# A change to a kernel

A Trainium2 kernel in raw Bass. Each change is traced through the code before it is run; then its result is given, and at the end why.

## The inputs

From the reference program:

~~~python
D_MODEL = 2048
BATCH = 1
SEQ = 256
DEPTH = 1
PLE_DIM = 256
CHUNK = 128
SGU_GROUPS = 8
SGU_GROUP_DIM = 128
SGU_WIDTH = SGU_GROUPS * SGU_GROUP_DIM
SB_HEADS = 8
SB_HEAD_DIM = 128
SB_WIDTH = SB_HEADS * SB_HEAD_DIM
Q_BLOCK = 128
FFN_HIDDEN = ((8 * D_MODEL + 3 * 256 - 1) // (3 * 256)) * 256
EPS = 1e-6
IN_COLS = 2 * SGU_WIDTH + 3 * SB_WIDTH + 2 * D_MODEL
N_MEM = 256
D_MIX = D_MODEL
D_CONV = 3 * D_MIX // 8
D_POOL = 3 * D_MIX // 8
D_XATT = D_MIX // 4
CONV_HEAD_DIM = 128
CONV_HEADS = D_CONV // CONV_HEAD_DIM
CONV_WIDTH = 3
POOL_WINDOWS = (2, 4, 8, 16)
POOL_GROUPS = len(POOL_WINDOWS)
POOL_GROUP_DIM = D_POOL // POOL_GROUPS
XATT_HEADS = 4
XATT_HEAD_DIM = D_XATT // XATT_HEADS
D_FF = ((8 * D_MODEL // 3 + 255) // 256) * 256
FFN_CONV_WIDTH = 3
D_IN = 3 * D_CONV + D_POOL + D_XATT
_drawn_inputs = setup_inputs
def setup_inputs(seed=0):
    out = dict(first_inputs(seed))
    for name, value in second_inputs(seed + 1).items():
        if name != "x":
            out[name + "_2"] = value
    return out
def setup_inputs(seed=0):
    import zlib
    import numpy as np
    out = dict(_drawn_inputs(seed))
    spreads = {}
    factors = {'sgu_norm_g': 4.246,
     'q_norm_g': 6.023,
     'k_norm_g': 6.213,
     'ple_norm_g': 6.022,
     'g_mem_2': 8.0,
     'pool_scale_2': 8.798,
     'ffn_conv_b_2': 26.861,
     'g_ffn_2': 5.13}
    for name, (base, spread) in spreads.items():
        noise = np.random.default_rng([zlib.crc32(name.encode()), seed]).standard_normal(out[name].shape)
        drawn = base * np.exp(spread * noise) if base else spread * noise
        out[name] = __import__('jax').numpy.asarray(drawn.astype(out[name].dtype))
    for name, factor in factors.items():
        out[name] = (out[name] * factor).astype(out[name].dtype)
    return out
~~~

## The kernel

This version passes the check below. Parts that the changes do not touch are left out, as marked.

~~~python
from contextlib import ExitStack
import numpy as np
import concourse.bass as bass
from concourse import mybir
P = 128
T = 256
D = 2048
FF = 5632
KF = FF // P
EPS = 1e-6
RAW = 4
RING = 4
WARM = 16
G = 1024
ALU = mybir.AluOpType
ACT = mybir.ActivationFunctionType
F32 = mybir.dt.float32
FR = mybir.dt.float32r
AX_X = mybir.AxisListType.X
GAINS = (
    ("attn", 16), ("gq", 1), ("gk", 1), ("sgu", 8), ("ffn", 16), ("ple", 16), ("mix", 16), ("mem", 16),
    ("ffn2", 16), ("conv", 18), ("pscale", 6), ("fconv", 264), ("fbias", 88),
    ("inv", 6), ("m4", 6), ("m8", 6), ("m16", 6), ("inv16", 96),
)
COL = {}
for _name, _n in GAINS:
# ... lines 27 to 33 stand in the diff
        self.n = 0
        self.ops = []
        self.waited = {}
    def wait(self, tokens):
        for token in tokens:
            if token is None:
                continue
            if isinstance(token, list):
                self.wait(token)
                continue
            sem, value = token
            if self.waited.get(sem.name, 0) < value:
                self.waited[sem.name] = value
                self.ops.append(lambda e, s=sem, v=value: e.wait_ge(s, v))
    def do(self, fn, *tokens):
        self.wait(tokens)
        self.n += 1
        self.ops.append(lambda e: fn(e).then_inc(self.sem, 1))
        return (self.sem, self.n)
    def plain(self, fn, *tokens):
        self.wait(tokens)
        self.ops.append(fn)
# ... lines 56 to 58 left out
class Loads:
# ... lines 60 to 62 left out
    def load(self, sem, dst, src, *tokens):
        self.count[sem.name] = self.count.get(sem.name, 0) + 16
        self.queue.plain(lambda e: e.dma_start(dst, src).then_inc(sem, 16), *tokens)
        return (sem, self.count[sem.name])
# ... lines 67 to 71 left out
class Chunk:
    def __init__(self, kind, after):
        self.kind = kind
        self.after = after
        self.drained = []
        self.last = None
        self.done = None
def two_block_kernel(nc, t, out):
    with ExitStack() as ctx:
# ... lines 81 to 91 left out
        o_wh = reserve(RING * 4096)
        o_wl = reserve(RING * 4096)
# ... lines 94 to 106 left out
        wh = view("wh", [P, RING, G], o_wh, FR)
        wl = view("wl", [P, RING, G], o_wl, FR)
        X = view("X", [P, 2, D], o_x)
# ... lines 110 to 117 left out
        Y = view("Y", [P, 1024], o_y)
        Z = view("Z", [P, 1024], o_z)
        YF = Y.rearrange("p (c t) -> p c t", c=4)
        YQ = Y.rearrange("p (q g c j) -> p q g c j", q=4, g=2, c=4)
        ZT = Z.rearrange("p (g c j) -> p c g j", g=8, c=4)
        ZA = Z.rearrange("p (g a e) -> p g a e", g=2, a=4)
        TA = tmp[:, 0:1024]
        ST = TA.rearrange("p (b c) -> p b c", b=2)
# ... lines 126 to 151 left out
        K = 1024
# ... lines 153 to 183 left out
        rows2 = view("rows2", [P, 2, 512], o_b + 84 * K)
# ... lines 185 to 192 left out
        act = Queue(sem("s_act"))
        dve = Queue(sem("s_dve"))
        gp = Queue(sem("s_gp"))
        loads = Loads(sp)
# ... lines 197 to 200 left out
        def at(step, fn):
            todo.setdefault(step, []).append(fn)
        def gemm_chunk(src, kind, operand, order, after=None, index=0, bank=None, between=()):
            chunk = Chunk(kind, after)
            if bank is None:
                chunk.before = chunks[-2] if len(chunks) > 1 else None
                chunk.bank = 2 * (len(chunks) % 2)
                chunks.append(chunk)
# ... lines 209 to 211 left out
            for i, k0 in enumerate(order):
                for fn in (f for j, f in between if j == i):
                    fn()
                granules.append((chunk, src[index, i], operand, k0, i == 0, i == len(order) - 1))
            chunk.last = len(granules) - 1
            if after is not None:
                at(chunk.last + RING, lambda s=chunk.last + RING: after(s, chunk))
# ... lines 219 to 224 left out
        def fold(sq, first, *tokens):
            k = dve.do(lambda e: e.tensor_tensor(sq[:, 0:512], sq[:, 0:512], sq[:, 512:1024], ALU.add), *tokens)
# ... lines 227 to 236 left out
        def norm_end(step, norm):
# ... lines 238 to 245 left out
            at(step, root)
            at(step + 1, invert)
        def squares(n, tok, norm):
            for b in range(2):
                norm["sq"] = act.do(lambda e, b=b: e.activation(TB[:, 512 * b:512 * b + 512],
                                                                X[:, b, 512 * n:512 * n + 512], ACT.Square,
# ... lines 252 to 260 left out
        def inverse(r, v, w, *tokens):
            return newton(r, v, w, dve.do(lambda e: e.reciprocal(r, r), *tokens))
        def newton(r, v, w, *tokens):
            k = dve.do(lambda e: e.scalar_tensor_tensor(w, r, -0.5, r, ALU.mult, ALU.mult), *tokens)
            k = dve.do(lambda e: e.tensor_tensor(w, w, v, ALU.mult), k)
            return dve.do(lambda e: e.scalar_tensor_tensor(r, w, 1.5, r, ALU.add, ALU.mult), k)
        def spread(step, j, src, src_tok, gname, dest, free, norm, gap=4):
            got = {}
            def first():
                got["hi"] = []
                for c in range(4 * j, 4 * j + 4):
                    got["hi"].append(act.do(lambda e, c=c: e.activation(dest.hi[:, c, :], src[:, c, :], ACT.Copy,
                                                                        scale=gain(gname, c)), src_tok(), free()))
                got["sq"] = act.do(lambda e: e.activation(TB, src[:, 4 * j:4 * j + 4, :].rearrange("p k t -> p (k t)"),
                                                          ACT.Square), part_tok.get("tb"))
            def second():
                for i, c in enumerate(range(4 * j, 4 * j + 4)):
                    dest.ready[c] = dve.do(lambda e, c=c: e.scalar_tensor_tensor(
                        dest.lo[:, c, :], src[:, c, :], gain(gname, c), dest.hi[:, c, :].bitcast(F32),
                        ALU.mult, ALU.subtract), got["hi"][i])
                got["part"] = part_tok["tb"] = fold(TB, j == 0, got["sq"])
            def third():
                norm_sum(got["part"], norm)
            at(step, first)
            at(step + 1, second)
            if j == 3:
                at(step + gap, third)
                norm_end(step + gap, norm)
        part_tok = {}
        def stage_rows(chunk, dst, scale, *tokens):
            tok = [act.do(lambda e, b=b: e.activation(dst[:, b, :], banks(chunk)[b], ACT.Copy, scale=scale[:, b:b + 1]),
                          chunk.done, *tokens) for b in range(2)]
# ... lines 293 to 312 stand in the diff
        def unfold(s, n, tok, gname, dest, free, norm):
# ... lines 314 to 320 stand in the diff
                    hi = act.do(lambda e, c=c, i=i: e.activation(tiles(dest.hi[:, c:c + 1, :]), ZT[:, i:i + 1],
                                                                 ACT.Copy, scale=gain(gname, c)), g["t"], free())
                    dest.ready[c] = dve.do(lambda e, c=c, i=i: e.scalar_tensor_tensor(
                        tiles(dest.lo[:, c:c + 1, :]), ZT[:, i:i + 1], gain(gname, c),
# ... lines 325 to 331 stand in the diff
        def residual(gname, dest, norm, free, n):
            def after(s, chunk):
                tok = [dve.do(lambda e, b=b: e.tensor_tensor(
                    X[:, b, 512 * n:512 * n + 512], banks(chunk)[b], X[:, b, 512 * n:512 * n + 512], ALU.add),
                    chunk.done, got_mats["x"]) for b in range(2)]
                chunk.drained = list(tok)
                unfold(s, n, tok, gname, dest, free, norm)
            return after
        st_tok = {}
        norm1 = {"rt": RT}
        norm2 = {"rt": RT}
        norm3 = {"rt": RT}
        norm4 = {"rt": RT}
        normm = {"rt": RTM}
        norm5 = {"rt": RT}
        norm6 = {"rt": RT}
        LSET = "natural_log_exp_and_others"
        act.plain(lambda e: e.preload_act_table_set("gelu_apprx_tanh_and_others"))
# ... lines 350 to 354 left out
        t_attn = loads.load(s_attn, cst[:, 0:16], t["cst"][:, 0:16])
        t_x = []
        def load_x(j):
            t_x.append(loads.load(s_in[j], XT[:, 2 * j:2 * j + 2, :], t["xt"][:, 2 * j:2 * j + 2, :]))
# ... lines 359 to 396 left out
        def after_vsgu(n):
            def after(s, chunk):
# ... lines 399 to 402 left out
                def z():
                    for b in range(2):
                        tok.append(act.do(lambda e, b=b: e.activation(VS[:, b, sl], banks(chunk)[b],
                                                                      ACT.Gelu_apprx_tanh, scale=RT[:, b:b + 1]),
                                          chunk.done, norm1["tok"]))
                    chunk.drained = list(tok)
# ... lines 409 to 422 left out
                    for b in range(2):
                        v = VS[:, b, sl].rearrange("p (g c) -> p g c", c=P)
                        vs_tok[n] = dve.do(lambda e, b=b, v=v: e.tensor_tensor(
                            v, v, ss[:, 4 * b:4 * b + 4].unsqueeze(2).broadcast_to([P, 4, P]), ALU.mult), g["r"], tok)
                at(s + 1, a)
                at(s + 2, b)
                at(s + 3, c)
                at(s + 4, d)
            return after
        vs_tok = {}
        u_tok = {}
        def after_u(n):
            def after(s, chunk):
                rows = rows1[n]
                g = {}
                def a():
                    g["u"] = [act.do(lambda e, b=b: e.activation(rows[:, b, :], banks(chunk)[b], ACT.Gelu_apprx_tanh,
                                                                 scale=RT[:, b:b + 1]), chunk.done, norm1["tok"])
# ... lines 441 to 453 stand in the diff
            loads.load(s_misc, WS[:], t["ws"])
            loads.load(s_misc, tri[:], t["tri"])
            got_mats["ident"] = loads.load(s_ident, ident[:], t["ident"])
            got_mats["ws"] = loads.load(s_misc, BS[:], t["bs"].partition_broadcast(P))
        def mask_ws():
            got_mats["wsm"] = dve.do(lambda e: e.tensor_tensor(WS[:], WS[:], tri[:].unsqueeze(1).broadcast_to([P, 8, P]),
                                                               ALU.mult), got_mats["ws"])
        at(20, mask_ws)
        bank_free = {4: None, 5: None, 6: None, 7: None}
        def sgu_pair(step, q):
            bk = 6 + q % 2
            g = {}
            def a():
                for i in range(2):
                    for b in range(2):
                        gg = 2 * q + i
                        g["mm"] = pe.do(lambda e, i=i, b=b, gg=gg: e.matmul(
                            ps[:, bk, i * T + b * P:i * T + b * P + P], VS[:, b, gg * P:(gg + 1) * P], WS[:, gg, :],
                            start=True, stop=True), vs_tok[q // 2], got_mats["wsm"], bank_free[bk])
            def b():
                g["y"] = []
                for i in range(2):
# ... lines 476 to 481 left out
                    g["y"].append(dve.do(lambda e, i=i, gg=gg: e.tensor_tensor(U[:, gg, :], U[:, gg, :],
# ... lines 483 to 490 left out
            at(step, a)
            at(step + 1, b)
            at(step + 2, c)
            at(step + 3, d)
        def after_qk(dst, g_ap, n):
            def after(s, chunk):
                rows = rows1[n]
                g = {}
                def a():
                    g["sq"] = [act.do(lambda e, b=b: e.activation(TB[:, 512 * b:512 * b + 512], banks(chunk)[b],
                                                                  ACT.Square, scale=RT[:, b:b + 1]),
                                      chunk.done, part_tok["tb"]) for b in range(2)]
                def b():
                    k = dve.do(lambda e: e.tensor_reduce(HS, TB.rearrange("p (g c) -> p g c", c=P), AX_X, ALU.add), g["sq"])
                    part_tok["tb"] = k
                    g["s"] = dve.do(lambda e: e.tensor_scalar(HV, HS, 1.0 / P, EPS, ALU.mult, ALU.add), k)
                def c():
                    g["v"] = act.do(lambda e: e.activation(HR, HV, ACT.Sqrt), g["s"])
                def d():
                    k = inverse(HR, HV, HW, g["v"])
                    k = dve.do(lambda e: e.tensor_tensor(
                        HR.rearrange("p (b h) -> p b h", b=2), HR.rearrange("p (b h) -> p b h", b=2),
                        RT.unsqueeze(2).broadcast_to([P, 2, 4]), ALU.mult), k)
                    g["r"] = [dve.do(lambda e, b=b: e.tensor_tensor(
                        rows[:, b, :].rearrange("p (h c) -> p h c", c=P), banks(chunk)[b].rearrange("p (h c) -> p h c", c=P),
                        HR[:, 4 * b:4 * b + 4].unsqueeze(2).broadcast_to([P, 4, P]), ALU.mult), k, rows_tok[n])
# ... lines 517 to 523 stand in the diff
                                                                scale=g_ap), g["t"], got_mats["gq"])
                    qk_tok.append(turned["z"])
                a()
                at(s + 1, b)
# ... lines 528 to 534 stand in the diff
        def after_va(n):
            def after(s, chunk):
                sl = slice(512 * n, 512 * n + 512)
                tok = [act.do(lambda e, b=b: e.activation(VA[:, b, sl], banks(chunk)[b], ACT.Copy,
                                                          scale=RT[:, b:b + 1]), chunk.done) for b in range(2)]
                chunk.drained = list(tok)
                va_tok.extend(tok)
            return after
        sg_tok = {}
        def after_gate(n):
            def after(s, chunk):
                chunk.drained = sg_tok[n] = [act.do(lambda e, b=b: e.activation(
                    SG[:, n, b, :], banks(chunk)[b], ACT.Sigmoid, scale=RT[:, b:b + 1]), chunk.done,
                    vs_tok[1], u_tok[1], rows_tok[1]) for b in range(2)]
            return after
        for n in range(2):
            gemm_chunk(t["w_in"], "N", h1, pairs16, after_vsgu(n), n)
        for n in range(2):
# ... lines 553 to 562 left out
        attention_from = len(granules) + RING + 1
# ... lines 564 to 566 left out
        def head(step, h):
# ... lines 568 to 595 left out
            def f3():
                pe.wait([g["lo"], bank_free[5]])
                for dst, m, src in ((slice(0, T), 1, slice(0, T)), (slice(P, T), 0, slice(T, 384)),
                                    (slice(T, 384), 1, slice(T, 384))):
                    for x in (TH, TL):
                        g["t"] = pe.do(lambda e, dst=dst, m=m, src=src, x=x: e.matmul(
                            ps[:, 5, dst], mats_r[:, m, :], x[:, src], start=x is TH and dst.start != P,
# ... lines 603 to 621 left out
                bank_free[6] = yb.ready[h]
            for i, f in zip((0, 1, 3, 4, 5, 7, 8, 9, 10, 12, 13), (f0, f1, f2, f2a, f2b, f3, f4, f5, f6, f7, f8)):
                at(step + i, f)
        head_tok = {}
        for h in range(8):
            head(attention_from + 7 * h, h)
        def after_ua(n):
            def after(s, chunk):
                chunk.drained = ua_tok[n] = [dve.do(lambda e, b=b: e.tensor_tensor(
                    SG[:, n, b, :], banks(chunk)[b], SG[:, n, b, :], ALU.mult), chunk.done, sg_tok[n]) for b in range(2)]
            return after
        ua_tok = {}
        def after_ub(n):
            def after(s, chunk):
                tok = [dve.do(lambda e, b=b: e.tensor_tensor(ST[:, b, :], banks(chunk)[b], SG[:, 4 + n, b, :], ALU.mult),
                              chunk.done, sg_tok[4 + n], head_tok[("o", 7)], head_tok["lt"], st_tok.get("free"))
                       for b in range(2)]
                chunk.drained = list(tok)
# ... lines 640 to 646 stand in the diff
                    lo = dve.do(lambda e: e.tensor_tensor(
                        tiles(merged.lo[:, 4 * n:4 * n + 4, :]), ZT,
                        tiles(merged.hi[:, 4 * n:4 * n + 4, :]).bitcast(F32), ALU.subtract), hi)
                    turned["z"] = lo
# ... lines 651 to 657 stand in the diff
            gemm_chunk(t["w_up_a"], "N", ya, pairs8, after_ua(n), n)
            gemm_chunk(t["w_up_b"], "N", yb, pairs8, after_ub(n), n)
        for n in range(4):
            gemm_chunk(t["w_o"], "N", merged, pairs16, residual("ffn", x1g, norm2, lambda: last_in.done, n), n)
        def after_ffn1(n):
            def after(s, chunk):
                g = {}
                h0 = T * (n % 2)
                def z():
                    g["s"] = [act.do(lambda e, b=b: e.activation(ST[:, b, h0:h0 + T], banks(chunk)[b][:, 0:T], ACT.Silu,
                                                                 scale=RT[:, b:b + 1]),
                                     chunk.done, norm2["tok"], st_tok.get("free")) for b in range(2)]
                    g["m"] = [dve.do(lambda e, b=b: e.scalar_tensor_tensor(
                        ST[:, b, h0:h0 + T], banks(chunk)[b][:, T:2 * T], RT[:, b:b + 1], ST[:, b, h0:h0 + T], ALU.mult,
# ... lines 672 to 678 stand in the diff
                    g["hi"] = act.do(lambda e: e.copy(tiles(act1.hi[:, c:c + 4, :]), ZT), g["t"])
                def c():
                    c = 2 * n - 2
                    tk = dve.do(lambda e: e.tensor_tensor(tiles(act1.lo[:, c:c + 4, :]), ZT,
                                                          tiles(act1.hi[:, c:c + 4, :]).bitcast(F32), ALU.subtract),
                                g["hi"])
                    turned["z"] = tk
                    for k in range(c, c + 4):
                        act1.ready[k] = tk
                d = 2 if n == 0 else 0
# ... lines 689 to 696 stand in the diff
            last_ffn = gemm_chunk(t["w_ffn_in"], "N", x1g, pairs16, after_ffn1(n), n)
        for n in range(4):
            out1 = gemm_chunk(t["w_ffn_out"], "N", act1, pairs44,
                              residual("ple", x2g, norm3, lambda: last_ffn.done, n), n)
        def late_loads():
            got_mats["pr"] = loads.load(s_late, PR[:], t["p"], out1.done)
            got_mats["mr"] = loads.load(s_mem, MR[:], t["mem"], out1.done)
        late_at = len(granules) + RING
        at(late_at, late_loads)
        def split_p():
            got_mats["phi"] = act.do(lambda e: e.copy(pp.hi[:], PR[:]), got_mats["pr"])
        def split_p2():
            pp.ready[0] = pp.ready[1] = dve.do(lambda e: e.tensor_tensor(pp.lo[:], PR[:], pp.hi[:].bitcast(F32),
                                                                         ALU.subtract), got_mats["phi"])
        at(late_at + 2, split_p)
        at(late_at + 3, split_p2)
        gate_tok = {}
        def after_pgate(n):
            def after(s, chunk):
                def z():
                    chunk.drained = gate_tok[n] = [act.do(lambda e, b=b: e.activation(
                        ST[:, b, :], banks(chunk)[b], ACT.Sigmoid, scale=RT[:, b:b + 1]), chunk.done, norm3["tok"],
                        st_tok["free"]) for b in range(2)]
                at(s + (2 if n == 0 else 0), z)
            return after
        def after_ple(n):
            def after(s, chunk):
                def a():
                    tok = [dve.do(lambda e, b=b: e.tensor_tensor(ST[:, b, :], banks(chunk)[b], ST[:, b, :], ALU.mult),
                                  chunk.done, gate_tok[n]) for b in range(2)]
                    chunk.drained = list(tok)
                    bank_free[4] = bank_free[5] = tok
                    xs = X[:, :, 512 * n:512 * n + 512]
                    xt = st_tok["free"] = dve.do(lambda e: e.tensor_tensor(xs, xs, ST, ALU.add), tok)
                    unfold(s + late, n, xt, "mix", x3g, lambda: out1.done, norm4)
                late = 2 if n == 0 else 1
                at(s + late, a)
            return after
        for n in range(4):
            last_pg = gemm_chunk(t["w_ple_gate"], "N", x2g, pairs16, after_pgate(n), n)
            gemm_chunk(t["w_ple"], "N", pp, (0,), after_ple(n), n, 4)
        z_tok = {}
        conv_tok = {}
        def after_z(name, uses, scale, norm):
            def after(s, chunk):
                g = {}
# ... lines 743 to 749 stand in the diff
                    turned["z"] = []
                    for i, (what, j) in enumerate(uses):
                        if what == "u":
                            tok = conv_tok[j] = dve.do(lambda e, i=i, j=j: e.tensor_tensor(
                                tiles(CU[:, j:j + 1, :]), ZT[:, 2 * i:2 * i + 1], ZT[:, 2 * i + 1:2 * i + 2], ALU.mult),
                                g["t"])
                        elif what == "cb":
                            tok = conv_tok[j] = dve.do(lambda e, i=i, j=j: e.tensor_tensor(
                                tiles(CU[:, j:j + 2, :]), ZT[:, 2 * i:2 * i + 2], tiles(CW[:, j:j + 2, :]), ALU.mult),
                                g["t"], conv_tok[j], conv_tok[j + 1])
                        else:
                            tok = act.do(lambda e, i=i, what=what, j=j: e.copy(
                                tiles(what[:, j:j + 2, :]), ZT[:, 2 * i:2 * i + 2]), g["t"])
                            z_tok[name].append(tok)
# ... lines 764 to 770 stand in the diff
            spread(late_at + step, j, MR, lambda: got_mats["mr"], "mem", mg, lambda: out1.done, normm)
        kv_tok = {}
        def after_vx(s, chunk):
            kv_tok["v"] = [act.do(lambda e, b=b: e.activation(VX[:, b, :], banks(chunk)[b], ACT.Copy,
                                                              scale=RTM[:, b:b + 1]), chunk.done, normm["tok"])
                           for b in range(2)]
            chunk.drained = list(kv_tok["v"])
        gemm_chunk(t["w_kv"], "N", mg, pairs16, after_z(99, ((KX, 0), (KX, 2)), RTM, normm), 0)
        kv_last = gemm_chunk(t["w_kv"], "N", mg, pairs16, after_vx, 1)
        CW = Z2[:, 0:6, :]
# ... lines 781 to 788 stand in the diff
            pr = TA[:, 0:512]
            pt = TA[:, 512:1024]
            g = {}
            def f0():
                for b in range(2):
                    g["z"] = pe.do(lambda e, b=b: e.matmul(ps[:, 4, b * T:(b + 1) * T], Z1[:, h, b * P:(b + 1) * P],
                                                           KX[:, h, :], start=True, stop=True),
                                   z_tok[0], z_tok[99], bank_free[4])
            def f1():
                m = dve.do(lambda e: e.tensor_reduce(mx, ps[:, 4, :].rearrange("p (b m) -> p b m", b=2), AX_X, ALU.max),
                           g["z"])
                n_ = dve.do(lambda e: e.tensor_scalar(nb, mx, -SC, None, ALU.mult), m, xt_tok.get("e"))
                for b in range(2):
                    g["e"] = act.do(lambda e, b=b: e.activation(pr[:, b * T:(b + 1) * T], ps[:, 4, b * T:(b + 1) * T],
                                                                ACT.Exp, bias=nb[:, b:b + 1], scale=SC,
                                                                accum_out=sums[:, b:b + 1]),
                                    n_, xt_tok.get("t"), xt_tok.get("r"))
                bank_free[4] = xt_tok["e"] = g["e"]
# ... lines 807 to 833 left out
            for i, f in zip((0, 1, 3, 5, 6, 8, 9), (f0, f1, f2, f3, f4, f5, f6)):
                at(step + i, f)
        for h in range(4):
            xhead(x_at + 7 * h, h)
# ... lines 838 to 841 left out
        def pool_tile(step, i):
# ... lines 843 to 845 left out
            def a():
                k0 = dve.do(lambda e: e.tensor_tensor(W1[:, 1:], v[:, 1:], v[:, 0:T - 1], ALU.add),
# ... lines 848 to 851 left out
            def widen(which):
                for f in which:
                    src, dst, sh = g["at"]
                    g["k"] = [
                        dve.do(lambda e, src=src, dst=dst, sh=sh, f=f: e.scalar_tensor_tensor(
                            dst[:, sh:], src[:, 0:T - sh], gain(f, i), src[:, sh:], ALU.mult, ALU.add), g["k"]),
                        dve.do(lambda e, src=src, dst=dst, sh=sh: e.tensor_copy(dst[:, 0:sh], src[:, 0:sh]))]
                    g["at"] = (dst, src, 2 * sh)
            def a3():
                src = g["at"][0]
                inv16 = cst[:, COL["inv16"] + 16 * i:COL["inv16"] + 16 * i + 16]
                k2 = dve.do(lambda e: e.tensor_tensor(scr, src[:, 0:16], inv16, ALU.mult), g["k"])
                k3 = dve.do(lambda e: e.scalar_tensor_tensor(v[:, 16:], src[:, 16:], gain("inv", i), v[:, 16:],
# ... lines 865 to 867 left out
            def b():
                g["hi"] = act.do(lambda e: e.copy(pool.hi[:, i, :], v), g["v"], kv_last.done)
# ... lines 870 to 872 left out
            at(step, a)
            at(step + 1, lambda: widen(flags[1:]))
            at(step + 2, a3)
            at(step + 3, b)
            at(step + 4, c)
        for i in range(6):
            pool_tile(pool_at + 3 * i, i)
        def conv_taps(step, j):
            g = {}
            def a():
                g["o"] = act.do(lambda e: e.activation(CW[:, j, :], CU[:, j, :], ACT.Copy, scale=gain("conv", 12 + j)),
                                conv_tok[j])
            def b():
                o = dve.do(lambda e: e.scalar_tensor_tensor(CW[:, j, 1:], CU[:, j, 0:T - 1], gain("conv", 6 + j),
                                                            CW[:, j, 1:], ALU.mult, ALU.add), g["o"])
                conv_tok[j] = dve.do(lambda e: e.scalar_tensor_tensor(CW[:, j, 2:], CU[:, j, 0:T - 2], gain("conv", j),
                                                                      CW[:, j, 2:], ALU.mult, ALU.add), o)
            at(step, a)
            at(step + 1, b)
        def conv_split(step, j):
            g = {}
            def a():
                g["hi"] = act.do(lambda e: e.copy(mix.hi[:, j:j + 2, :], CU[:, j:j + 2, :]), conv_tok[j])
            def b():
                mix.ready[j] = mix.ready[j + 1] = dve.do(lambda e: e.tensor_tensor(
                    mix.lo[:, j:j + 2, :], CU[:, j:j + 2, :], mix.hi[:, j:j + 2, :].bitcast(F32), ALU.subtract), g["hi"])
            at(step, a)
            at(step + 1, b)
        z_uses = ((("u", 1), ("u", 2)), (("u", 3), ("u", 4)), (("u", 5), ("cb", 0)), (("cb", 2), ("cb", 4)))
        for n in range(4):
# ... lines 903 to 912 stand in the diff
                for c in range(3):
                    src = bk[c // 2][:, (c % 2) * T:(c % 2 + 1) * T]
                    m = 6 + 3 * q + c
                    hi = dve.do(lambda e, src=src, m=m, c=c: e.tensor_scalar(mix.hi[:, m, :], src,
                                                                             gain("pscale", 3 * q + c), None,
                                                                             ALU.mult), chunk.done)
                    mix.ready[m] = dve.do(lambda e, src=src, m=m, c=c: e.scalar_tensor_tensor(
                        mix.lo[:, m, :], src, gain("pscale", 3 * q + c), mix.hi[:, m, :].bitcast(F32),
                        ALU.mult, ALU.subtract), hi)
                chunk.drained = [mix.ready[6 + 3 * q + 2]]
                bank_free[chunk.bank] = bank_free[chunk.bank + 1] = chunk.drained
            return after
        def pool_product(q):
            gemm_chunk(t["pool_w"], "P", pool, (3 * q,), after_pool(q), q, 4)
        pool_product(0)
        for n in range(4):
            gemm_chunk(t["w_out"], "N", mix, MIX_ORDER, residual("ffn2", x4g, norm5, lambda: None, n), n,
                       between=((2, lambda: pool_product(1)),) if n == 0 else ())
# ... lines 931 to 941 stand in the diff
                def a():
                    g["f"] = act.do(lambda e: e.copy(tiles(YF), ZT), g["t"])
                    g["c"] = [act.do(lambda e, c=c: e.activation(C[:, c, :], YF[:, c, :], ACT.Identity,
                                                                 scale=gain("fconv", 176 + 4 * n + c),
                                                                 bias=gain("fbias", 4 * n + c)), g["f"], part_tok["tb"])
                              for c in range(4)]
                    turned["z"] = g["f"]
                def b():
                    g["o"] = []
                    for c in range(4):
                        o = dve.do(lambda e, c=c: e.scalar_tensor_tensor(
                            C[:, c, 1:], YF[:, c, 0:T - 1], gain("fconv", 88 + 4 * n + c), C[:, c, 1:],
                            ALU.mult, ALU.add), g["c"][c])
                        g["o"].append(o)
                    for c in range(4):
                        g["o"][c] = dve.do(lambda e, c=c: e.scalar_tensor_tensor(
                            C[:, c, 2:], YF[:, c, 0:T - 2], gain("fconv", 4 * n + c), C[:, c, 2:],
                            ALU.mult, ALU.add), g["o"][c])
                    turned["y"] = [g["c"], g["o"]]
                def c_():
                    g["s"] = act.do(lambda e: e.activation(TB[:, 0:512], TB[:, 0:512], ACT.Silu), g["o"])
                def d():
                    g["m"] = dve.do(lambda e: e.tensor_tensor(TB[:, 0:512], TB[:, 0:512], TB[:, 512:1024], ALU.mult),
                                    g["s"])
                def f():
                    g["hi"] = act.do(lambda e: e.copy(hi, TB[:, 0:512]), g["m"])
                def h():
# ... lines 969 to 979 stand in the diff
        fin = {}
        def load_gf():
            fin["gf"] = loads.load(s_gf, GF[:], t["gfin"].partition_broadcast(P), last_up.done)
        at(len(granules) + RING, load_gf)
        def store(b, c0, c1, tok):
            fin["out"] = loads.load(s_out, out[:, b, c0:c1], X[:, b, c0:c1], tok)
        def after_down(n):
            def after(s, chunk):
                sl = slice(512 * n, 512 * n + 512)
                tok = [dve.do(lambda e, b=b: e.tensor_tensor(X[:, b, sl], banks(chunk)[b], X[:, b, sl], ALU.add),
                              (chunk.half, chunk.done)[b]) for b in range(2)]
                chunk.drained = list(tok)
                if n < 3:
                    def a():
                        squares(n, tok, norm6)
                    def b():
                        fin[n] = dve.do(lambda e: e.tensor_tensor(
                            X[:, :, sl], X[:, :, sl], GF[:, sl].unsqueeze(1).broadcast_to([P, 2, 512]), ALU.mult),
# ... lines 998 to 1003 left out
                sq = [act.do(lambda e, b=b: e.activation(TB[:, 512 * b:512 * b + 512], X[:, b, sl], ACT.Square,
                                                         accum_out=SUMS[:, b, n:n + 1]), tok[b]) for b in range(2)]
                norm6["sq"] = sq[1]
                gained = dve.do(lambda e: e.tensor_tensor(X[:, 0, sl], X[:, 0, sl], GF[:, sl], ALU.mult), sq[0])
                rows_root(norm6)
                rows_invert(norm6)
                def by_dve(b, c0, c1):
                    store(b, c0, c1, dve.do(lambda e: e.tensor_scalar(X[:, b, c0:c1], X[:, b, c0:c1], RT[:, b:b + 1], None,
                                                                      ALU.mult), norm6["tok"], gained, fin[2]))
                def by_act(b, c0, c1):
                    store(b, c0, c1, act.do(lambda e: e.activation(X[:, b, c0:c1], X[:, b, c0:c1], ACT.Copy,
# ... lines 1015 to 1019 left out
                store(1, 1536, 2048, dve.do(lambda e: e.scalar_tensor_tensor(
                    X[:, 1, sl], X[:, 1, sl], RT[:, 1:2], GF[:, sl], ALU.mult, ALU.mult), norm6["tok"]))
# ... lines 1022 to 1030 left out
        def fetch(i):
            slot = i % RAW
            in_tok[i] = loads.load(s_slot[slot], raw[:, slot, :], granules[i][1], lo_tok[i - RAW] if i >= RAW else None)
        def multiply(i):
            chunk, _, operand, k0, first, last = granules[i]
            r = i % RING
            bk = banks(chunk)
            need = [lo_tok[i]]
            if first and chunk.before is not None:
                assert chunk.before.drained
                need.append(chunk.before.drained)
# ... lines 1042 to 1051 left out
            if chunk.kind == "N":
                order = [(a, b) for a in range(2) for b in range(2)]
                if last:
                    order.sort(key=lambda ab: ab[1])
                for a, b in order:
# ... lines 1057 to 1062 left out
                    stop = last and a == 1
                    mms += [(bk[b], x_hi, w_hi, start, False), (bk[b], x_hi, w_lo, False, False),
                            (bk[b], x_lo, w_hi, False, stop)]
            else:
                opened = set()
                for n, (k, c, wi) in enumerate(tiles):
# ... lines 1069 to 1073 left out
                    stop = last and all(c2 != c for _, c2, _ in tiles[n + 1:])
# ... lines 1075 to 1085 left out
            chunk.done = pe_tok[i]
        def load_rows(q):
            got_mats["x"] = loads.load(s_x, X[:, :, 512 * q:512 * q + 512], t["x"][:, :, 512 * q:512 * q + 512])
        def load_constants():
            got_mats["cst"] = loads.load(s_cst, cst[:, 16:NCONST], t["cst"][:, 16:NCONST])
            got_mats["raw"] = loads.load(s_mats, mats_in[:], t["mats"])
# ... lines 1092 to 1099 left out
        steps = max(max(todo) + 1, total + RING)
        s = 0
        while s < steps or todo:
            if s == 0:
                for fn in todo.pop(0):
                    fn()
# ... lines 1106 to 1109 left out
            elif s < total:
                free = pe_tok[s - RING] if s >= RING else None
                r, slot = s % RING, s % RAW
                hi = act.do(lambda e, r=r, slot=slot: e.copy(wh[:, r, :], raw[:, slot, :]), in_tok[s], free)
# ... lines 1114 to 1120 left out
            while s in todo:
                for fn in todo.pop(s):
                    fn()
            assert not any(k <= s for k in todo)
            if 0 <= s - RING + 1 < total:
                multiply(s - RING + 1)
# ... lines 1127 to 1156 left out
def kernel(**inputs):
# ... lines 1158 to 1191 left out
    arrays = {
# ... lines 1193 to 1202 left out
        "w_out": stream(i["w_out_2"][0], [k // 2 for k in MIX_ORDER]),
# ... lines 1204 to 1213 left out
~~~

## The check

Each version is built for the chip and then run in the instruction-level simulator with its race detector on. The run must end, and the outputs must be finite and agree with the reference within bounds. A version can fail by a data race, a semaphore race, a deadlock, NaN or inf, wrong values, a read of memory that it has not written, or a refusal by the build. The simulator fills memory that was never written with NaN and refuses most reads of bytes that still belong to an earlier tile.

## Change 1, to the kernel above

~~~diff
--- before.py
+++ after.py
@@ -27,7 +27,7 @@
     COL[_name] = sum(n for _, n in GAINS[:len(COL)])
 NCONST = sum(n for _, n in GAINS)
 POOL_TILES = ((0, 0), (0, 1), (1, 0), (1, 1), (1, 2), (2, 1), (2, 2))
-MIX_ORDER = (12, 14, 0, 6, 8, 2, 10, 4)
+MIX_ORDER = (12, 14, 0, 6, 8, 10, 2, 4)
 class Queue:
     def __init__(self, sem):
         self.sem = sem
@@ -293,20 +293,28 @@
             chunk.drained = list(tok)
             return tok
         turned = {"n": 0, "y": [], "z": []}
-        def turn(src, *tokens):
+        def turn(step, src, steps, *tokens):
             sem_ = s_turn[turned["n"] % 4]
             turned["n"] += 1
             for b in range(2):
                 done = dve.do(lambda e, b=b: e.transpose(YQ[:, :, b].rearrange("p q c j -> p c q j"),
                                                          src[:, b, :].rearrange("p (c q j) -> p c q j", c=4, q=4)),
                               *tokens, turned["y"])
+            turned["rows"] = done
+            moved = turned["y"] = []
+            free = turned["z"]
+            def move(a):
+                for q in range(4):
+                    token = loads.load(sem_, ZA[32 * q:32 * q + 32, :, a, :],
+                                       Y[32 * a:32 * a + 32, 256 * q:256 * q + 256].rearrange("p (g e) -> p g e", g=2),
+                                       done, free)
+                if a == 3:
+                    moved.append(token)
             for a in range(4):
-                for q in range(4):
-                    moved = loads.load(sem_, ZA[32 * q:32 * q + 32, :, a, :],
-                                       Y[32 * a:32 * a + 32, 256 * q:256 * q + 256].rearrange("p (g e) -> p g e", g=2),
-                                       done, turned["z"])
-            turned["y"] = [moved]
-            turned["rows"] = done
+                if a * steps < 4:
+                    move(a)
+                else:
+                    at(step + a * steps // 4, lambda a=a: move(a))
             return moved
         def tiles(x):
             return x.rearrange("p c (g j) -> p c g j", g=8)
@@ -314,7 +322,7 @@
             g = {}
             def a():
                 squares(n, tok, norm)
-                g["t"] = turn(X[:, :, 512 * n:512 * n + 512], tok)
+                g["t"] = turn(s + 1, X[:, :, 512 * n:512 * n + 512], 2, tok)
             def b():
                 for i in range(4):
                     c = 4 * n + i
@@ -325,7 +333,7 @@
                         tiles(dest.hi[:, c:c + 1, :]).bitcast(F32), ALU.mult, ALU.subtract), hi)
                 turned["z"] = [hi, dest.ready[c]]
             at(s + 1, a)
-            at(s + 4, b)
+            at(s + 5, b)
             if n == 3:
                 at(s + 3, lambda: rows_root(norm))
                 at(s + 4, lambda: rows_invert(norm))
@@ -441,13 +449,13 @@
                               for b in range(2)]
                     chunk.drained = g["u"]
                 def b():
-                    g["t"] = turn(rows, g["u"])
+                    g["t"] = turn(s + 1, rows, 2, g["u"])
                     rows_tok[n] = turned["rows"]
                 def c():
                     u_tok[n] = turned["z"] = act.do(lambda e: e.copy(tiles(U[:, 4 * n:4 * n + 4, :]), ZT), g["t"])
                 a()
                 at(s + 1, b)
-                at(s + 4, c)
+                at(s + 5, c)
             return after
         rows_tok = {}
         def load_sgu():
@@ -517,7 +525,7 @@
                         for b in range(2)]
                     chunk.drained = g["r"]
                 def f():
-                    g["t"] = turn(rows, g["r"])
+                    g["t"] = turn(s + 4, rows, 4, g["r"])
                     rows_tok[n] = turned["rows"]
                 def h():
                     turned["z"] = act.do(lambda e: e.activation(tiles(dst[:, 4 * n:4 * n + 4, :]), ZT, ACT.Copy,
@@ -528,7 +536,7 @@
                 at(s + 2, c)
                 at(s + 3, d)
                 at(s + 4, f)
-                at(s + 7, h)
+                at(s + 10, h)
             return after
         qk_tok = []
         va_tok = []
@@ -640,7 +648,7 @@
                 m = dve.do(lambda e: e.tensor_tensor(ST, ST, SG[:, n, :, :], ALU.add), tok, ua_tok[n])
                 g = {}
                 def a():
-                    g["t"] = turn(ST, m)
+                    g["t"] = turn(s + 1, ST, 2, m)
                     st_tok["free"] = turned["rows"]
                 def b():
                     hi = act.do(lambda e: e.copy(tiles(merged.hi[:, 4 * n:4 * n + 4, :]), ZT), g["t"])
@@ -651,7 +659,7 @@
                     for c in range(4 * n, 4 * n + 4):
                         merged.ready[c] = lo
                 at(s + 1, a)
-                at(s + 4, b)
+                at(s + 5, b)
             return after
         pairs8 = (0, 2, 4, 6)
         for n in range(4):
@@ -672,7 +680,7 @@
                         ALU.mult), g["s"][b], chunk.done) for b in range(2)]
                     chunk.drained = g["s"] + g["m"]
                 def a():
-                    g["t"] = turn(ST, g["m"])
+                    g["t"] = turn(s + 1, ST, 4, g["m"])
                     st_tok["free"] = turned["rows"]
                 def b():
                     c = 2 * n - 2
@@ -689,8 +697,8 @@
                 at(s + d, z)
                 if n % 2:
                     at(s + 1, a)
-                    at(s + 4, b)
-                    at(s + 5, c)
+                    at(s + 7, b)
+                    at(s + 8, c)
             return after
         pairs44 = tuple(range(0, 44, 2))
         for n in range(22):
@@ -743,7 +751,7 @@
                 def a():
                     g["st"] = stage_rows(chunk, rows2, scale, norm["tok"], rows2_tok.get("free"))
                 def b():
-                    g["t"] = turn(rows2, g["st"])
+                    g["t"] = turn(s + 1, rows2, 2, g["st"])
                     rows2_tok["free"] = turned["rows"]
                 def c():
                     z_tok[name] = []
@@ -764,7 +772,7 @@
                         turned["z"].append(tok)
                 at(s, a)
                 at(s + 1, b)
-                at(s + 4, c)
+                at(s + 5, c)
             return after
         rows2_tok = {}
         for j, step in enumerate((7, 13, 21, 26)):
@@ -781,8 +789,8 @@
         CU = Z2[:, 6:12, :]
         z_first = (((Z1, 0), (Z1, 2)), ((Z1, 4), (Z1, 6)), ((Z1, 8), ("u", 0)))
         first_z = [gemm_chunk(t["w_in2"], "N", x3g, pairs16, after_z(n, z_first[n], RT, norm4), n) for n in range(3)]
-        x_at = first_z[0].last + RING + 5
-        pool_at = first_z[2].last + RING + 5
+        x_at = first_z[0].last + RING + 6
+        pool_at = first_z[2].last + RING + 6
         SC = float(P) ** -0.5
         xt_tok = {}
         def xhead(step, h):
@@ -903,10 +911,10 @@
             ch = gemm_chunk(t["w_in2"], "N", x3g, pairs16, after_z(3 + n, z_uses[n], RT, norm4), 3 + n)
             for i, (what, j) in enumerate(z_uses[n]):
                 if what == "u":
-                    conv_taps(ch.last + RING + 5 + i, j)
+                    conv_taps(ch.last + RING + 6 + i, j)
                 else:
-                    conv_split(ch.last + RING + 5, j)
-        conv_taps(first_z[2].last + RING + 5, 0)
+                    conv_split(ch.last + RING + 6, j)
+        conv_taps(first_z[2].last + RING + 6, 0)
         def after_pool(q):
             def after(s, chunk):
                 bk = banks(chunk)
@@ -931,11 +939,12 @@
         def after_ffn2(n):
             def after(s, chunk):
                 C = TB.rearrange("p (k t) -> p k t", k=4)
+                w = 3 if n == 0 else 0
                 g = {}
                 def z():
                     g["st"] = stage_rows(chunk, ST, RT, norm5["tok"], st_tok.get("free"))
                 def y():
-                    g["t"] = turn(ST, g["st"])
+                    g["t"] = turn(s + w + 1, ST, 4, g["st"])
                     st_tok["free"] = turned["rows"]
                 hi = act2.hi[:, 2 * n:2 * n + 2, :].rearrange("p k t -> p (k t)")
                 lo = act2.lo[:, 2 * n:2 * n + 2, :].rearrange("p k t -> p (k t)")
@@ -969,11 +978,10 @@
                     tk = dve.do(lambda e: e.tensor_tensor(lo, TB[:, 0:512], hi.bitcast(F32), ALU.subtract), g["hi"])
                     act2.ready[2 * n] = act2.ready[2 * n + 1] = tk
                     part_tok["tb"] = tk
-                w = 3 if n == 0 else 0
                 at(s + w, z)
                 at(s + w + 1, y)
                 for i, fn in enumerate((a, b, c_, d, f, h)):
-                    at(s + w + 4 + i, fn)
+                    at(s + w + 7 + i, fn)
             return after
         for n in range(22):
             last_up = gemm_chunk(t["w_up2"], "N", x4g, pairs16, after_ffn2(n), n)
~~~

### Trace

1. Hunks in order.
- `MIX_ORDER`: k-pairs 10 and 2 swap; touches `mix.ready` timing and the `w_out` stream.
- `turn(step, src, steps, *tokens)`: the 16 Y-to-Z DMAs split into four `move(a)` calls, some deferred by `at`; touches Y, Z, `s_turn`, `turned["y"]`.
- `unfold`: steps=2, consumer s+4 to s+5.
- `after_u`: steps=2, consumer s+5.
- `after_qk`: turn at s+4, steps=4, consumer s+7 to s+10.
- `after_ub`: steps=2, consumer s+5.
- `after_ffn1`: steps=4, consumers s+7 and s+8.
- `after_z`: steps=2, consumer s+5.
- `x_at`, `pool_at`, `conv_taps`, `conv_split`: one step later.
- `after_ffn2`: `w` moved up, steps=4, consumers start at s+w+7 instead of s+w+4.

2. `MIX_ORDER`. Let L be the last granule of the final z chunk. `pool_product(0)` is granule L+1. `w_out` n=0 takes L+2 (12), L+3 (14), then `pool_product(1)` at L+4, then L+5 (0), L+6 (6), L+7 (8), L+8 (10), L+9 (2), L+10 (4). `multiply(s - RING + 1)` runs granule g at step g+3, after that step's functions. Pair 10 multiplies at L+11; `after_pool(1)` runs at L+4+RING = L+8. Pair 8 multiplies at L+10, also after L+8. Pair 2 multiplies at L+12; `conv_split` starts at L+10 and sets `mix.ready` at L+11. Pair 6 needs `after_pool(0)` at L+5, multiply L+9. The host side uses `for k in MIX_ORDER` too, so the stream agrees. Closed.

3. `turn` itself. steps=2: a=0 and 1 pass `a * steps < 4`; a=2 and a=3 land at step+1. steps=4: a=0 is immediate, then step+1, +2, +3. Does the consumer see a full token? `moved` is a list filled at a==3, and `wait` recurses into it when the consumer is recorded. The last token carries the count for all 16 DMAs (16 × 16 = 256 more on that semaphore), so it waits for every one, consistent with the Trainium skill's DMA page, where only the full increment means landed data. Each call site passes its own actual step, so no `at` lands in the past. Every consumer is later than its last move.

4. Is there a cycle? Each move waits on `done` and `free`, both recorded earlier; each transpose waits on tokens recorded earlier. Every wait in the new code names an earlier recorded instruction, so the split adds no cycle.

5. The new contract. `free = turned["z"]` and the transposes' wait on `turned["y"]` are taken when `turn` is called. So the previous turn's last move and its reader of Z must already be recorded. The question for each site: does the next turn come after the previous consumer? For pairs of 8 granules handlers are 8 steps apart.

6. `after_u`: turn s+1, consumer s+5, next turn no earlier than s+9. Closed. `after_qk`: turn s+4, consumer s+10, next same-kind turn s+12. Would a u chunk after a qk chunk break it? `rows_tok[n]` is read by qk and set without a wait by u, which puts u first. The chunk list in 553 to 562, ahead of `attention_from`, is left out; the distance from the last `qk_tok` append to head 0 is not settled here.

7. `after_ub`: ua and ub take 4 granules each, so turns are 8 apart and the consumer is 4 after. With U the last ub granule, `merged.ready[12..15]` is set at U+9; taking pairs16 as ascending, pair 12 of `w_o` is granule U+7, multiplied at U+10. Closed. `unfold` gives the same figures: ready at last+9, multiply at last+10, next turn 4 after the consumer.

8. `after_ffn1`: turns on odd n, 16 apart; turn s+1, `turned["z"]` set at s+8, next turn s+17. The last writes `act1.ready[40..43]` at R+12, while pair 40 is the 21st granule of `w_ffn_out`. Closed.

9. `after_ple`, Q the last `w_ffn_out` granule: n=0 turns at Q+16, consumes at Q+20; n=1 turns at Q+24. Then steps of 9. The last consumes at M+10 with M the last ple granule; z 99 turns at M+13 and consumes at M+17; z 0 turns at M+29. Closed. The conv and pool steps: z consumer at last+9, `conv_taps`, `x_at` and `pool_at` start at last+10; the `cb` products at L+9 follow taps of tile 5 at L+2 and L+3. Closed.

10. `after_ffn2` is a site with an uneven offset. Let s0 be the n=0 handler step; n=1 runs at s0+8, since the `w_up2` chunks use pairs16.
- n=0, w=3: `z` s0+3, `y` (turn) s0+4, moves at s0+4, 5, 6, 7, then `a` at s0+3+7 = s0+10, `b` s0+11.
- n=1, w=0: `z` s0+8, `y` (turn) s0+9.
So the second turn is recorded at s0+9, one step before `a` of n=0 at s0+10. With the former offset `a` was at s0+7 and `b` at s0+8, both before s0+9.

11. Following it. At s0+9 `turned["y"]` is turn 0's full list, so the transposes of n=1 wait for turn 0's DMAs to finish reading Y, then write Y. `free` is `turned["z"]` from the last `unfold` of `w_out`, not from `a` of n=0. `move(0)` of turn 1 therefore writes Z (`ZA[32 * q:..., :, 0, :]`) waiting only on `done` and that stale token.

12. At s0+10 `a` of n=0 records `e.copy(tiles(YF), ZT)` with the wait `g["t"]`, turn 0's list only. It reads all of Z while `move(0)` of turn 1 may write part of it, and writes all of Y, which the n=1 transposes also write and turn 1's DMAs read. Does some other wait order them? The n=1 transposes wait for the n=1 `stage_rows` on ACT, recorded before this copy; that orders nothing after it. The copy carries no wait on DVE's n=1 transposes or on turn 1's semaphore. `move(0)` waits for DVE, not for the copy. Could the ACT copies of `raw` between them bring an order? They wait on `in_tok` and PE, neither of which covers turn 1's transposes of Y. No printed line closes it.

13. Later effects: even if Z survived, Y would hold either n=0's unfolded data or n=1's transposed rows, so `C` and `act2` would be wrong. For n=1 and on, `a` is at s+7, `b` at s+8, next turn at s+9, which is clear; TB is clear too, with `h` of n=0 at s0+15 queued ahead of `a` of n=1 at the same step.

14. Weighing. Ordering conflicts on Y and Z between `ffn2` n=0 and n=1 exist on every schedule, since no wait joins them, and a race detector meets them before the outputs are compared. Wrong values would be the second result. The hidden `attention_from` distance is only a possible extra fault. The forecast is a data race at the first `ffn2` hand-over.

Verdict before the run: it fails with a data race (chance of passing: 4 in 100).

### Result

The version failed with a data race.

~~~text
RaceCondition: Single-core race (core 0)
WRITE(Y_60) without proper synchronization with prior op WRITE(Y_60) which is DVE instruction #1261, but this WRITE is only synchronized with DVE instructions through #1258.
Prior Instruction I-9097 : DVE StreamTranspose wait:S[s_turn1]>=3072 out=[dt.float32@Y_60_set:[[1024, 128], [32, 4], [256, 4], [1, 32]]] in=[dt.float32@tmp_58_set:[[2048, 128], [1, 512]]]  update:S[s_dve]++1
Current Instruction I-5567 : ACT TensorCopy wait:S[s_turn1]>=3072 out=[dt.float32@Y_60_set:[[1024, 128], [1, 1024]]] in=[dt.float32@Z_61_set:[[1024, 128], [32, 4], [128, 8], [1, 32]]]  update:S[s_act]++1
~~~

## Trying a fix

Steps 10 to 12 found it: the ACT TensorCopy into Y is `a` of `after_ffn2` n=0; DVE #1261 is an n=1 transpose; both wait only `s_turn1` 3072. A repair must record n=0's `a` and `b` before s0+9, with all four moves before `a`.

~~~diff
--- before.py
+++ after.py
@@ -945,5 +945,5 @@
                     g["st"] = stage_rows(chunk, ST, RT, norm5["tok"], st_tok.get("free"))
                 def y():
-                    g["t"] = turn(s + w + 1, ST, 4, g["st"])
+                    g["t"] = turn(s + w + 1, ST, 2 if n == 0 else 4, g["st"])
                     st_tok["free"] = turned["rows"]
                 hi = act2.hi[:, 2 * n:2 * n + 2, :].rearrange("p k t -> p (k t)")
@@ -982,5 +982,5 @@
                 at(s + w + 1, y)
                 for i, fn in enumerate((a, b, c_, d, f, h)):
-                    at(s + w + 7 + i, fn)
+                    at(s + 7 + i, fn)
             return after
         for n in range(22):
~~~

For n=0 the moves are recorded at s0+4 and s0+5, `a` at s0+7 and `b` at s0+8, so the n=1 turn at s0+9 takes their tokens. The token list is full before `a`; with steps=4 the last move would follow `a` in step s0+7. Other n keep their split. `h` of n=0 at s0+12 precedes the next TB use at s0+15. The remaining risk is a hidden fault later or in left-out lines, judged small. Chance of passing: 92 in 100.

The patched version passed the check.

The run confirms that the race is gone and no other shows; the patched version was not run on a chip. The patch cures the fault: the n=1 turn now receives live tokens. It gives up part of the spread, for n=0 only: two steps, not four. Two words are too strong. "Wait only" omits the staged rows the transposes await through `*tokens`, and for "must", a later n=1 turn would serve too.

## Why change 1 failed

The rule is in `wait`: it orders only the tokens it receives, and `turn` takes `turned["y"]` and `turned["z"]` when it is called. Before the change `a` and `b` stood at s0+7 and s0+8, ahead of the next turn. The Trainium skill's architecture overview calls unsynchronised access by two engines to one memory a real hazard, so the values on a chip can be wrong too (not run).

The trace in hindsight. The forecast before the run was right, and steps 10 to 12 decided it. The Z conflict of step 12 follows from the other stale token, `turned["z"]`; the message does not name it, and the same repair removes it. Step 6 left the distance to head 0 open on left-out lines; the patched version keeps the s+10 consumer and passes, which settles that doubt for the check. Step 10 took `pairs16` as eight granules long, a list not printed; the message fits that.

To carry over. When a hand-off through shared buffers takes its tokens at record time and its consumer is moved later, compare each consumer's step with the next producer's step, including the one instance that carries an extra start offset: there the 8-step spacing shrinks to 5.
